# A change to a kernel

A Trainium2 kernel in raw Bass for eight cores. Each change is traced through the code before it is run; then its result is given, and at the end why.

## The reference

~~~python
import math
import jax, jax.numpy as jnp
from jax import lax
import numpy as np
D_MODEL = 2048
BATCH = 4
SEQ = 2048
DEPTH = 1
DA_HEADS = 8
DA_HEAD_DIM = 64
D_ATTN = DA_HEADS * 2 * DA_HEAD_DIM
ROPE_THETA = 500000.0
ROT_DIM = DA_HEAD_DIM // 4
Q_BLOCK = 128
D_CONV = 1024
CONV_WIDTH = 31
NORM_EPS = 1e-6
SUBLN_EPS = 1e-5
LN_EPS = 1e-5
SPLITS = (D_ATTN, D_ATTN, D_ATTN, D_ATTN, 2 * D_CONV, D_CONV, D_MODEL, D_MODEL)
D_IN = D_ATTN * 4 + 2 * D_CONV + D_CONV + 2 * D_MODEL
kernel_name = 'hybrid_diffattn_conformer_gated_merge'
def lambda_init_fn(layer):
    return 0.8 - 0.6 * math.exp(-0.3 * layer)
def rms_norm(x, w, eps):
    xf = x.astype(jnp.float32)
    y = xf * lax.rsqrt(jnp.mean(xf * xf, axis=-1, keepdims=True) + eps)
    return (y * w.astype(jnp.float32)).astype(x.dtype)
def layer_norm(x, g, b, eps):
    xf = x.astype(jnp.float32)
    mu = jnp.mean(xf, axis=-1, keepdims=True)
    xc = xf - mu
    var = jnp.mean(xc * xc, axis=-1, keepdims=True)
    y = xc * lax.rsqrt(var + eps) * g.astype(jnp.float32) + b.astype(jnp.float32)
    return y.astype(x.dtype)
def partial_rotary(x, positions):
    half = ROT_DIM // 2
    inv_freq = ROPE_THETA ** (-jnp.arange(0, ROT_DIM, 2, dtype=jnp.float32) / ROT_DIM)
    ang = positions.astype(jnp.float32)[:, None] * inv_freq[None, :]
    cos = jnp.cos(ang)[None, :, None, None, :]
    sin = jnp.sin(ang)[None, :, None, None, :]
    xf = x.astype(jnp.float32)
    x1 = xf[..., :half]
    x2 = xf[..., half:ROT_DIM]
    r1 = (x1 * cos - x2 * sin).astype(x.dtype)
    r2 = (x2 * cos + x1 * sin).astype(x.dtype)
    return jnp.concatenate([r1, r2, x[..., ROT_DIM:]], axis=-1)
def diff_attention(q, k, v, lam):
    B, S, H, _, d = q.shape
    nb = S // Q_BLOCK
    scale = d ** -0.5
    qb = q.reshape(B, nb, Q_BLOCK, H, 2, d).transpose(1, 0, 2, 3, 4, 5)
    kpos = jnp.arange(S)
    neg = jnp.finfo(jnp.float32).min
    def block(args):
        qblk, i = args
        s = jnp.einsum('bqhcd,bkhcd->bhcqk', qblk, k,
                       preferred_element_type=jnp.float32) * scale
        qpos = i * Q_BLOCK + jnp.arange(Q_BLOCK)
        mask = qpos[:, None] >= kpos[None, :]
        s = jnp.where(mask, s, neg)
        p = jax.nn.softmax(s, axis=-1)
        a = p[:, :, 0] - lam * p[:, :, 1]
        return jnp.einsum('bhqk,bkhe->bqhe', a.astype(v.dtype), v)
    o = lax.map(block, (qb, jnp.arange(nb)))
    return o.transpose(1, 0, 2, 3, 4).reshape(B, S, H, 2 * d)
def causal_depthwise_conv(u, w, b):
    c = u.shape[-1]
    y = lax.conv_general_dilated(
        u, w[:, None, :].astype(u.dtype), window_strides=(1,),
        padding=[(CONV_WIDTH - 1, 0)], dimension_numbers=('NWC', 'WIO', 'NWC'),
        feature_group_count=c)
    return y + b.astype(u.dtype)
def setup_inputs(seed: int = 0) -> dict:
    key = jax.random.key(seed)
    ks = jax.random.split(key, 20)
    f32 = jnp.float32
    L = DEPTH
    def nrm(k, shape, scale):
        return jax.random.normal(k, shape, f32) * scale
    return {
        'x': jax.random.normal(ks[0], (BATCH, SEQ, D_MODEL), f32),
        'norm_pre_w': 1.0 + nrm(ks[1], (L, D_MODEL), 0.01),
        'w_in': nrm(ks[2], (L, D_MODEL, D_IN), D_MODEL ** -0.5),
        'lambda_q1': nrm(ks[3], (L, DA_HEAD_DIM), 0.1),
        'lambda_k1': nrm(ks[4], (L, DA_HEAD_DIM), 0.1),
        'lambda_q2': nrm(ks[5], (L, DA_HEAD_DIM), 0.1),
        'lambda_k2': nrm(ks[6], (L, DA_HEAD_DIM), 0.1),
        'subln_w': 1.0 + nrm(ks[7], (L, 2 * DA_HEAD_DIM), 0.01),
        'w_o_attn': nrm(ks[8], (L, D_ATTN, D_MODEL), D_ATTN ** -0.5),
        'b_glu': nrm(ks[9], (L, 2 * D_CONV), 0.01),
        'w_dw': nrm(ks[10], (L, CONV_WIDTH, D_CONV), CONV_WIDTH ** -0.5),
        'b_dw': nrm(ks[11], (L, D_CONV), 0.01),
        'ln_g': 1.0 + nrm(ks[12], (L, D_CONV), 0.01),
        'ln_b': nrm(ks[13], (L, D_CONV), 0.01),
        'w_pw2': nrm(ks[14], (L, D_CONV, D_MODEL), D_CONV ** -0.5),
        'b_pw2': nrm(ks[15], (L, D_MODEL), 0.01),
        'w_out': nrm(ks[16], (L, D_MODEL, D_MODEL), D_MODEL ** -0.5),
        'norm_post_w': 1.0 + nrm(ks[17], (L, D_MODEL), 0.01),
    }
def reference(x, norm_pre_w, w_in, lambda_q1, lambda_k1, lambda_q2, lambda_k2, subln_w,
              w_o_attn, b_glu, w_dw, b_dw, ln_g, ln_b, w_pw2, b_pw2, w_out, norm_post_w):
    B, S, _ = x.shape
    positions = jnp.arange(S)
    split_points = [int(p) for p in np.cumsum(SPLITS)[:-1]]
    for l in range(DEPTH):
        h = rms_norm(x, norm_pre_w[l], NORM_EPS)
        proj = h @ w_in[l]
        q, k, v, z_a, u_glu, z_c, ga, gc = jnp.split(proj, split_points, axis=-1)
        q = partial_rotary(q.reshape(B, S, DA_HEADS, 2, DA_HEAD_DIM), positions)
        k = partial_rotary(k.reshape(B, S, DA_HEADS, 2, DA_HEAD_DIM), positions)
        v = v.reshape(B, S, DA_HEADS, 2 * DA_HEAD_DIM)
        lam_init = lambda_init_fn(l)
        lam = (jnp.exp(jnp.sum(lambda_q1[l].astype(jnp.float32) * lambda_k1[l].astype(jnp.float32)))
               - jnp.exp(jnp.sum(lambda_q2[l].astype(jnp.float32) * lambda_k2[l].astype(jnp.float32)))
               + lam_init)
        o = diff_attention(q, k, v, lam)
        o = rms_norm(o, subln_w[l], SUBLN_EPS) * (1.0 - lam_init)
        o = o.reshape(B, S, D_ATTN) * jax.nn.silu(z_a)
        y_attn = o @ w_o_attn[l]
        u = u_glu + b_glu[l]
        u = u[..., :D_CONV] * jax.nn.sigmoid(u[..., D_CONV:])
        u = causal_depthwise_conv(u, w_dw[l], b_dw[l])
        u = layer_norm(u, ln_g[l], ln_b[l], LN_EPS)
        u = jax.nn.silu(u) * jax.nn.silu(z_c)
        y_conv = u @ w_pw2[l] + b_pw2[l]
        m = jax.nn.sigmoid(ga) * y_attn + jax.nn.sigmoid(gc) * y_conv
        out = m @ w_out[l]
        x = x + rms_norm(out, norm_post_w[l], NORM_EPS)
    return x
~~~

## The kernel

This version passes the check below. Parts that the changes do not touch are left out, as marked.

~~~python
import math
from contextlib import ExitStack
import numpy as np
import ml_dtypes
import concourse.bass as bass
import concourse.mybir as mybir
from concourse.bass_utils import run_bass_kernel_spmd
F32 = mybir.dt.float32
BF16 = mybir.dt.bfloat16
I32 = mybir.dt.int32
AF = mybir.ActivationFunctionType
ALU = mybir.AluOpType
AX = mybir.AxisListType
D = 2048
S = 2048
# ... lines 16 to 23 left out
class Trk:
    ENG = ('pe', 'act', 'dve', 'pool', 'sp')
# ... lines 26 to 37 left out
    def _wait(self, e, key, val):
        if self.seen[e].get(key, 0) >= val:
            return
        if key == e and val > self.cnt[e]:
            return
        self.seen[e][key] = val
        self.prog[e].append(('wait', key, val))
# ... lines 45 to 58 left out
    def _record(self, tok, reads, writes):
        for r in reads:
            lst = self.readers.setdefault(r, [])
            for i, (k, v) in enumerate(lst):
                if k == tok[0]:
                    lst[i] = (k, max(v, tok[1]))
                    break
            else:
                lst.append(tok)
        for w in writes:
            self.lastw[w] = tok
            self.readers[w] = []
    def op(self, e, fn, reads=(), writes=(), sig=True):
        self._deps(e, reads, writes)
        if sig:
            self.cnt[e] += 1
            tok = (e, self.cnt[e])
            if e == 'pe':
                self.pe_dirty = False
        else:
            tok = (e, self.cnt[e] + 1)
            if e == 'pe':
                self.pe_dirty = True
        self.prog[e].append(('op', fn, sig))
        self._record(tok, reads, writes)
        return tok
    def dma(self, e, out, in_, reads=(), writes=(), key=None):
        assert key is not None
        if key not in self.dsem:
            self.dsem[key] = self.es.enter_context(self.nc.semaphore("d%d" % len(self.dsem)))
        self._deps(e, reads, writes)
        self.dcnt[key] = self.dcnt.get(key, 0) + 16
        self.prog[e].append(('dma', (out, in_), key))
        tok = (key, self.dcnt[key])
        self._record(tok, reads, writes)
        return tok
    def handover(self, olds, news):
        best = {}
        for o in olds:
            tk = self.lastw.get(o)
            toks = list(self.readers.get(o, ()))
            if tk is not None:
                toks.append(tk)
# ... lines 102 to 147 left out
def emit(nc, half_d, progs):
# ... lines 149 to 156 left out
    with nc.Block() as block:
# ... lines 158 to 170 left out
        def _(eng):
            run('sp', eng)
# ... lines 173 to 184 left out
P_GLU, P_ZA, P_Q0, P_Q, P_K0, P_K, P_F = 0, 8, 12, 13, 16, 17, 28
# ... lines 186 to 189 left out
class Half:
    def __init__(self, half):
        self.half = half
        if half == 0:
# ... lines 194 to 198 left out
            self.fill = ((('v', 1), ('z', 0, 1)), (('v', 2), ('z', 2)), (('z', 3), ('v', 3), ('z', 4)), (('z', 5, 6, 7),))
        else:
# ... lines 201 to 205 left out
            self.fill = ((('v', 1), ('z', 0)), (('z', 1), ('v', 2)), (('z', 2, 3), ('v', 3)), (('z', 4, 5, 6, 7),))
# ... lines 207 to 213 left out
    def steps(self):
        out = []
        for si, (q0, nq) in enumerate(self.slots):
            t0 = self.first // 128 + q0
            lst = []
            if nq == 2:
                lst.append([(t0, 0, 256, 0, True), (t0 + 1, 128, 128, 256, True)])
                lst += [[(k, 0, 256, 0, False), (k + 1, 0, 256, 256, False)] for k in range(0, t0, 2)]
            else:
                r = t0 % 4
                ent = [(t0 - r + i, 0, 128, 128 * i, False) for i in range(r)] + [(t0, 0, 128, 128 * r, True)]
                lst.append(ent)
                lst += [[(k + i, 0, 128, 128 * i, False) for i in range(4)] for k in range(0, t0 - r, 4)]
            for n, ent in enumerate(lst):
                out.append((si, q0, nq, ent, n == 0, n == len(lst) - 1))
        return out
def build():
# ... lines 231 to 234 left out
    io = {"xf": dram("xf", [S * D], F32),
          "xr": dram("xr", [1152, D], F32),
          "wp": dram("wp", [44, 128, 4096], F32),
          "wop": dram("wop", [8, 128, 4096], F32),
# ... lines 239 to 245 left out
          "usc": dram("usc", [8, 128, 1184], BF16, kind="Internal"),
# ... lines 247 to 249 left out
    with es:
        ps = es.enter_context(nc.psum_tensor("ps", [128, 4096], F32))[:, :]
# ... lines 252 to 254 left out
        for half in range(2):
            with ExitStack() as mem:
                t = Trk(nc, es, sem, dsem)
                program(nc, t, Half(half), io, ps, mem)
                progs.append(t)
# ... lines 260 to 262 left out
    def __init__(self, base, at=0):
        self.base, self.at = base, at
# ... lines 265 to 275 left out
def program(nc, t, H, io, ps, mem):
    NO, NH, NU, NX, HALO, NT, NK = H.no, H.nh, H.nu, H.nx, H.halo, H.nt, H.nk
    XM, FM = max(n for _, n in H.xg), max(n for _, n in H.fg)
    NG = len(H.fg)
# ... lines 280 to 282 left out
    def sb(name, cols, dt):
        return mem.enter_context(nc.sbuf_tensor("%s%d" % (name, half), [128, cols], dt))[:, :]
    hTo_a = sb("hTo", 16 * NH, BF16)
    hTx_a = sb("hTx", 16 * NX, BF16) if NX else None
    wring = sb("wring", 16384, BF16)
    zoz_a = sb("zoz", NT * 1024, BF16)
    uT_a = sb("uT", 8 * NU, BF16)
# ... lines 290 to 295 left out
    hTo = hTo_a.rearrange("p (a n) -> p a n", a=16)
    hTx = hTx_a.rearrange("p (a n) -> p a n", a=16) if NX else None
# ... lines 298 to 326 left out
    def bank(b, n=512, off=0):
        return ps[:, 512 * b + off:512 * b + off + n]
# ... lines 329 to 332 left out
    Sx = m.f32(NX) if NX else None
    So_end = m.at
    u4 = m.bf(4 * NU).rearrange("p (j n) -> p j n", j=4)
# ... lines 336 to 338 left out
    dgx = [md.f32(128) for k in range(9)] if NX else []
    mq = Bump(r1, So_end)
    xsq = [mq.f32(4 * XM) for k in range(2)]
    m.at = max(m.at, mq.at)
# ... lines 343 to 350 left out
    xso = [m.f32(4 * 160).rearrange("p (a n) -> p a n", a=4) for k in range(4)] if NX else []
    Rx = Bump(r1, rx_at).f32(NX) if NX else None
# ... lines 353 to 378 left out
    if not NX:
# ... lines 380 to 385 left out
    if NX:
        m2 = Bump(hTx_a)
        ozT = m2.bf(8 * NO).rearrange("p (h n) -> p h n", h=8)
        wopb = [m2.bf(4096).rearrange("p (w a n) -> p w a n", w=2, a=8) for k in range(2)]
    else:
        ozT = m.bf(8 * NO).rearrange("p (h n) -> p h n", h=8)
        wopb = [b.bf(4096).rearrange("p (w a n) -> p w a n", w=2, a=8) for b in (m, mo)]
    mi = Bump(zoz_a)
    xs.append(mi.f32(4 * XM))
# ... lines 395 to 402 left out
    def load_panel(k, slot):
        dst = wring[:, 4096 * slot:4096 * (slot + 1)]
        for c in range(4):
            t.dma('pool', dst[:, 1024 * c:1024 * (c + 1)], io["wp"][k, :, 1024 * c:1024 * (c + 1)],
                  writes=[('W', slot, c)], key=('Wk', slot, c))
    loaded = set()
    def load_upto(k):
        for n in range(k + 1):
            if n < P_F and n not in loaded:
                loaded.add(n)
                load_panel(n, n % 4)
# ... lines 414 to 418 left out
    t.dma('act', cfs[:, 0:CF_N], io["cf"], writes=['cf'], key='cf')
    t.dma('act', cbs, io["cb"], writes=['cb'], key='cb')
# ... lines 421 to 452 left out
    def piece(base, c, n, q, k):
        at = (base + c) * D + 512 * n * q
        return io["xf"][at:at + 512 * n].rearrange("(p a n) -> p a n", p=128, a=4)
    def x_load(idx):
        g, q = divmod(idx, 4)
        c, n = H.xg[g]
        t.dma('sp', xs[idx % 8][:, :, 0:n], piece(0, c, n, q, idx), writes=[('xs', idx % 8)], key=('xs', idx % 8))
    def xt_load(idx):
        g, q = divmod(idx, 4)
        c, n = H.xtg[g]
        t.dma('sp', xso[idx % 4], piece(NH, c, n, q, idx), writes=[('xso', idx % 4)], key=('xso', idx % 4))
# ... lines 464 to 478 left out
    def own_half(idx):
        g, q = divmod(idx, 4)
        c, n = H.xg[g]
        x_half(xs[idx % 8][:, :, 0:n], ('xs', idx % 8), q, n, hTo[:, 4 * q:4 * q + 4, c:c + n], ('hTo', g, q))
# ... lines 483 to 500 left out
    def halo_copy():
        t.op('dve', lambda e: e.tensor_copy(out=hTx[:, :, NX - 32:NX], in_=hTo[:, :, 0:32]), reads=[('hTo', 0, q) for q in range(4)],
             writes=[('hTx', 7, q) for q in range(4)])
        t.op('dve', lambda e: e.tensor_copy(out=Sx[:, NX - 32:NX], in_=So[:, 0:32]), reads=[('So', 0)], writes=[('Sx', 7)])
    own_res = [('hTo', g, q) for g in range(3) for q in range(4)]
    oth_res = [('hTx', k, q) for k in range(8) for q in range(4)] if NX else []
    own_r = [('R1', g) for g in range(3)]
    def sum_cols(srcs, rd):
        for i, sv in enumerate(srcs):
            t.op('pe', lambda e, i=i, sv=sv: e.matmul(bank(6, 1, i), lhsT=sv, rhs=onesf[:, 0:1], start=True, stop=True),
                 reads=['onesf'] + rd, writes=[('ps', 6)], sig=(i == len(srcs) - 1))
# ... lines 512 to 514 left out
    def own_sums(g):
        sum_cols([So[:, c:c + 128] for c in tiles_of(g)], [('So', g)])
    def own_roots(g):
        rsqrt(rgrp[:, g, :], bank(6, 3), 3, 1024.0 / D, 1e-6, [('ps', 6)], [('rgrp', g)])
# ... lines 519 to 521 left out
    def own_factors(g):
        c0, n = H.xg[g]
        for i, c in enumerate(tiles_of(g)):
            t.op('pe', lambda e, i=i, c=c: e.matmul(bank(7, 128, c - c0), lhsT=onesf, rhs=dg[i], start=True, stop=True),
                 reads=['onesf', ('dg', i)], writes=[('ps', 7)])
        t.op('act', lambda e: e.activation(out=R1[:, c0:c0 + n], in_=bank(7, n), func=AF.Copy), reads=[('ps', 7)], writes=[('R1', g)])
    def own_cols():
        sum_cols([So[:, HALO + 128 * i:HALO + 128 * i + 128] for i in range(NT)], [('So', g) for g in range(3)])
        rsqrt(rcol[:, NX // 128:NK], bank(6, NT), NT, 1024.0 / D, 1e-6, [('ps', 6)], ['rcolo'])
    def oth_sums():
        sum_cols([Sx[:, 128 * i:128 * i + 128] for i in range(9)], [('Sx', k) for k in range(8)])
        rsqrt(rcol[:, 0:9], bank(6, 9), 9, 1024.0 / D, 1e-6, [('ps', 6)], ['rcolx'])
    def oth_factors():
        for i in range(9):
            t.op('dve', lambda e, i=i: e.tensor_scalar(out=dgx[i], in0=ident, scalar1=rcol[:, i:i + 1], scalar2=1024.0, op0=ALU.mult, op1=ALU.mult),
                 reads=['cb', 'rcolx'], writes=[('dgx', i)])
    def oth_spread():
        for g in range(3):
            b = 7 - g
            for i in range(3):
                t.op('pe', lambda e, i=i, g=g, b=b: e.matmul(bank(b, 128, 128 * i), lhsT=onesf, rhs=dgx[3 * g + i], start=True, stop=True),
                     reads=['onesf', ('dgx', 3 * g + i)], writes=[('ps', b)], sig=(i == 2))
            t.op('act', lambda e, g=g, b=b: e.activation(out=Rx[:, 384 * g:384 * g + 384], in_=bank(b, 384), func=AF.Copy),
                 reads=[('ps', b)], writes=[('Rx', g)])
    gbase = {}
    gcnt = [0, 0]
    def glu_mm(cc, g, base=None, quart=False, mid=None, spare=None):
        w, rw = panel(P_GLU + cc)
        c, n = H.xg[g]
        if base is None:
            base = 2 * (gcnt[0] % 2)
            gcnt[0] += 1
        gbase[cc, g] = base
        step = 4 if quart else 16
        for k, (d0, x) in enumerate((d0, x) for d0 in range(0, 16, step) for x in (1, 0)):
            for dc in range(d0, d0 + step):
                t.op('pe', lambda e, dc=dc, x=x: e.matmul(
                    bank(base + x, n), lhsT=w[:, dc, 128 * x:128 * x + 128], rhs=hTo[:, dc, c:c + n],
                    start=(dc == 0), stop=(dc == 15)), reads=[rw[dc // 4], ('hTo', g, dc // 4)], writes=[('ps', base + x)], sig=(dc == 15))
            if mid and k == (3 if quart else 0):
                mid()
            if spare and k in (1, 3, 5):
                spare()
    def glu_ev(cc, g):
        par = gcnt[1] % 2
        gcnt[1] += 1
        base = gbase[cc, g]
        c, n = H.xg[g]
        Rg = R1[:, c:c + n]
        tgv, tav = tg_b[par][:, 0:n], ta[par][:, 0:n]
        u0 = c + 32 - HALO
        t.op('dve', lambda e: e.tensor_tensor(out=tgv, in0=bank(base + 1, n), in1=Rg, op=ALU.mult),
             reads=[('ps', base + 1), ('R1', g)], writes=[('tg', par)])
        t.op('act', lambda e: e.activation(out=tgv, in_=tgv, func=AF.Sigmoid, bias=bglu[:, 8 + cc:9 + cc]),
             reads=[('tg', par), 'cf'], writes=[('tg', par)])
        t.op('dve', lambda e: e.tensor_tensor(out=tav, in0=bank(base, n), in1=Rg, op=ALU.mult),
             reads=[('ps', base), ('R1', g)], writes=[('ta', par)])
        t.op('dve', lambda e: e.scalar_tensor_tensor(out=uT[:, cc, u0:u0 + n], in0=tav, scalar=bglu[:, cc:cc + 1],
                                                     in1=tgv, op0=ALU.add, op1=ALU.mult),
             reads=[('ta', par), ('tg', par), 'cf'], writes=[('uT', cc, g)])
        if g == 2:
            t.dma('sp', io["usc"][cc, :, 0:NU], uT[:, cc, :], reads=[('uT', cc, k) for k in range(3)] + ['uT0'], writes=[('usc', cc)], key=('usc', cc))
# ... lines 584 to 590 stand in the diff
        t.op('dve', lambda e: e.tensor_tensor(
            out=wdg[cc % 2], in0=p32.unsqueeze(1).to_broadcast([128, 32, 32]),
            in1=w4v[:, cc, :].unsqueeze(2).to_broadcast([128, 32, 32]), op=ALU.mult),
            reads=['cb', 'cw'], writes=[('wdg', cc % 2)])
    ccnt = [0]
    def conv(cc):
        rd = [('wdg', cc % 2)] + [('u4', i) for i in range(4)]
        for th, (c, n) in enumerate(H.fg):
            b = 4 + ccnt[0] % 2
            ccnt[0] += 1
            for q in range(8):
                for j in range(4):
                    t.op('pe', lambda e, q=q, j=j, c=c, n=n, b=b: e.matmul(
                        ps[32 * j:32 * j + 32, 512 * b:512 * b + n], lhsT=wdg[cc % 2][:, j * 8 + q, :],
                        rhs=u4[:, j, c + 1 + 4 * q:c + 1 + 4 * q + n], start=(q == 0), stop=(q == 7)),
                        reads=rd, writes=[('ps', b)], sig=(q == 7 and j == 3))
            hc = slice(c, c + n)
            yv = ysq[:, 0:n]
            t.op('act', lambda e, b=b, hc=hc, n=n: e.activation(out=yT[:, cc, hc], in_=bank(b, n), func=AF.Identity, bias=bdw[:, cc:cc + 1]),
                 reads=[('ps', b), 'cf'], writes=[('yT', cc, th)])
            if cc == 0:
                t.op('act', lambda e, hc=hc: e.activation(out=s2[:, hc], in_=yT[:, cc, hc], func=AF.Square),
                     reads=[('yT', cc, th)], writes=[('s2', th)])
            else:
                t.op('act', lambda e, hc=hc, yv=yv: e.activation(out=yv, in_=yT[:, cc, hc], func=AF.Square),
                     reads=[('yT', cc, th)], writes=['ysq'])
                a0, an = (yT[:, 0, hc], ('yT', 0, th)) if cc == 1 else (s1[:, hc], ('s1', th))
                t.op('dve', lambda e, hc=hc, a0=a0: e.tensor_tensor(out=s1[:, hc], in0=a0, in1=yT[:, cc, hc], op=ALU.add),
                     reads=[an, ('yT', cc, th)], writes=[('s1', th)])
                t.op('dve', lambda e, hc=hc, yv=yv: e.tensor_tensor(out=s2[:, hc], in0=s2[:, hc], in1=yv, op=ALU.add),
                     reads=[('s2', th), 'ysq'], writes=[('s2', th)])
    all_s1 = [('s1', g) for g in range(NG)]
    all_s2 = [('s2', g) for g in range(NG)]
    def stats():
        for k, sv, nm in ((0, s1, 's1'), (1, s2, 's2')):
            for th, (c, n) in enumerate(H.fg):
                b = 2 + NG * k + th
                t.op('pe', lambda e, b=b, sv=sv, c=c, n=n: e.matmul(bank(b, n), lhsT=onesf, rhs=sv[:, c:c + n], start=True, stop=True),
                     reads=['onesf', (nm, th)], writes=[('ps', b)])
        def banks(b):
            return ps[:, 512 * b:512 * (b + NG)].rearrange("p (g n) -> p g n", g=NG)[:, :, 0:FM]
        def grp(v):
            return v.rearrange("p (g n) -> p g n", g=NG)
        t.op('act', lambda e: e.activation(out=grp(s1), in_=banks(2), func=AF.Copy), reads=[('ps', 2 + k) for k in range(NG)], writes=all_s1)
        t.op('dve', lambda e: e.tensor_tensor(out=s2, in0=s1, in1=s1, op=ALU.mult), reads=all_s1, writes=all_s2)
        t.op('dve', lambda e: e.tensor_tensor(out=grp(s2), in0=banks(2 + NG), in1=grp(s2), op=ALU.subtract),
             reads=[('ps', 2 + NG + k) for k in range(NG)] + all_s2, writes=all_s2)
        t.op('act', lambda e: e.activation(out=s2, in_=s2, func=AF.Sqrt, bias=eps5), reads=all_s2 + ['eps5'], writes=all_s2)
    def stats_end():
        t.op('dve', lambda e: e.reciprocal(out=s2, in_=s2), reads=all_s2, writes=all_s2)
    def ln_epi(cc):
        yn = [('yT', cc, g) for g in range(NG)]
        t.op('dve', lambda e: e.tensor_tensor(out=yT[:, cc, :], in0=yT[:, cc, :], in1=s1, op=ALU.subtract), reads=yn + all_s1, writes=yn)
        t.op('dve', lambda e: e.tensor_tensor(out=yT[:, cc, :], in0=yT[:, cc, :], in1=s2, op=ALU.mult), reads=yn + all_s2, writes=yn)
        t.op('act', lambda e: e.activation(out=uT[:, cc, 32:NU], in_=yT[:, cc, :], func=AF.Silu, scale=lng[:, cc:cc + 1], bias=lnb[:, cc:cc + 1]),
             reads=yn + ['cf'], writes=[('uT', cc, g) for g in range(3)] + [('u2T', cc, g) for g in range(NG)])
    class Banks:
        def __init__(self, ids):
            self.ids, self.n = ids, 0
        def take(self):
            self.n += 1
            return self.ids[(self.n - 1) % len(self.ids)]
    def tok_tile(kt):
        if kt < NX // 128:
            return (lambda dc: hTx[:, dc, 128 * kt:128 * kt + 128]), oth_res
        c = HALO + 128 * kt - NX
        return (lambda dc: hTo[:, dc, c:c + 128]), own_res
    def proj_chunks(pk, tiles, box, banks, evac):
        def pc(c):
# ... lines 660 to 665 left out
            for dc in range(8 * (c % 2), 8 * (c % 2) + 8):
                t.op('pe', lambda e, dc=dc: e.matmul(bank(b, 256, 256 * x), lhsT=get(dc), rhs=w[:, dc, :], start=(dc == 0), stop=(dc == 15)),
                     reads=[box['rw'][dc // 4]] + rd, writes=[('ps', b)], sig=(dc == 15 and x == len(tiles) - 1))
# ... lines 669 to 674 left out
    def za_unit(g, tiles, banks):
        def evac(b):
# ... lines 677 to 679 left out
            i0 = tiles[0] - NX // 128
            for x in range(k):
                t.op('act', lambda e, x=x: e.activation(out=zat[p][:, 256 * x:256 * x + 256], in_=bank(b, 256, 256 * x), func=AF.Silu,
# ... lines 683 to 691 left out
    ksw = io["ks"].rearrange("h (c j d) n -> j (h c) d n", c=2, j=8, d=8)
    qsw = io["qs"].rearrange("h (c j d) n -> j (h c) d n", c=2, j=8, d=8)
    kcnt = [0]
    def moving(g):
        c, n, t0, own = KG[g]
        if own:
            return (lambda dc: hTo[:, dc, c:c + n]), own_res, R1[:, c:c + n], own_r
        return (lambda dc: hTx[:, dc, c:c + n]), oth_res, Rx[:, c:c + n], [('Rx', c // 384)]
    def chunk_mm(pk, ci, g, b):
# ... lines 701 to 703 left out
        for dc in range(16):
            t.op('pe', lambda e, dc=dc: e.matmul(bank(b, n), lhsT=w[:, dc, 128 * ci:128 * ci + 128], rhs=get(dc), start=(dc == 0), stop=(dc == 15)),
                 reads=[rw[dc // 4]] + rd, writes=[('ps', b)], sig=(dc == 15))
    def chunk_out(isq, j, g, fill):
# ... lines 708 to 710 left out
        at = t0 - H.first if isq else t0
        fill(kst[k][:, 0:n], ('kst', k))
        t.dma('sp', (qsw if isq else ksw)[j][:, :, at:at + n], kst[k][:, 0:n], reads=[('kst', k)],
              writes=[('qs' if isq else 'ks', j, g)], key=('kst', k))
    def kq_plain(pk, isq, jp, ci, g, banks):
# ... lines 716 to 719 left out
        chunk_out(isq, 2 * jp + ci, g, lambda o, nm: t.op(
            'dve', lambda e: e.tensor_tensor(out=o, in0=bank(b, n), in1=rv, op=ALU.mult), reads=[('ps', b)] + rn, writes=[nm]))
    def pair2(v, n):
        return v[:, 0:2 * n].rearrange("p (a n) -> p a n", a=2)
    def cs_load(g):
        n = KG[g][1]
        t.dma('sp', csb[:, 0:2 * n], io["cst"][g, :, 0:2 * n], writes=['csb'], key='csb')
# ... lines 727 to 731 left out
    def kq_rope(pk, isq, g, banks):
# ... lines 733 to 737 left out
        for ci in range(2):
            t.op('dve', lambda e, ci=ci: e.tensor_tensor(out=r[ci], in0=bank(bs[ci], n).unsqueeze(1).to_broadcast([128, 2, n]), in1=pair2(crs, n), op=ALU.mult),
# ... lines 740 to 745 left out
    def load_head(h):
        t.dma('sp', KT[h % 2], io["ks"][h, :, 0:128 * NK], reads=[('ks', j, g) for j in range(8) for g in range(len(KG))], writes=[('KT', h % 2)], key=('KT', h % 2))
        t.dma('sp', QT[h % 2], io["qs"][h, :, 0:NO], reads=[('qs', j, g) for j in range(8) for g in range(NG)], writes=[('QT', h % 2)], key=('QT', h % 2))
    vcnt = [0]
    def v_unit(g, tiles, banks):
        slot = g % 2
        def evac(b):
            vcnt[0] += 1
            for x, kt in enumerate(tiles):
                sv = bank(b, 256, 256 * x).rearrange("p (h e) -> p h e", h=2)
# ... lines 756 to 769 left out
    def emit_qk(n):
# ... lines 771 to 775 left out
        for k, (kt, qo, qn, o, masked) in enumerate(ent):
            for c in range(2):
                t.op('pe', lambda e, kt=kt, qo=qo, qn=qn, o=o, c=c: e.matmul(
                    bank(pb + c, qn, o), lhsT=KT[hp][64 * c:64 * c + 64, 128 * kt:128 * kt + 128],
                    rhs=QT[hp][64 * c:64 * c + 64, 128 * q0 + qo:128 * q0 + qo + qn], start=True, stop=True),
                    reads=rd, writes=[('ps', pb + c)], sig=(k == len(ent) - 1 and c == 1))
# ... lines 782 to 786 left out
        for kt, qo, qn, o, masked in ent:
            if masked:
                masks.append((et[:, :, o:o + 128], ('ET', n % 3)))
# ... lines 790 to 796 left out
    def emit_pv(n):
# ... lines 798 to 801 left out
        for i, (kt, sub, o) in enumerate(todo):
            begin = first and sub not in [y[1] for y in todo[:i]]
            final = last and sub not in [y[1] for y in todo[i + 1:]]
            for c in range(2):
                t.op('pe', lambda e, kt=kt, sub=sub, o=o, c=c, begin=begin, final=final: e.matmul(
                    bank(4 + sub, 129, 256 * c), lhsT=et[:, c, o:o + 128], rhs=VA[slot][:, kt, hl, 0:129],
                    start=(begin and c == 0), stop=(final and c == 1)),
                    reads=[('ET', n % 3), ('VA', slot, kt), ('Vone', slot)], writes=[('ps', 4 + sub)],
                    sig=c == 1 and (i == len(todo) - 1 or final))
# ... lines 811 to 834 left out
    def finalize(h, si, q0, nq):
# ... lines 836 to 850 left out
        def late(q, key, cost, e):
            q.append((key, ready, cost, e))
# ... lines 853 to 899 left out
    def oz_turns(h, banks):
        def turn(i0, i1):
# ... lines 902 to 904 left out
            for i in range(i0, i1):
                t.op('pe', lambda e, i=i: e.transpose(out=bank_bf(b)[:, 128 * (i - i0):128 * (i - i0) + 128], in_=zoz[:, i, 128 * h:128 * h + 128],
                                                      identity=ident),
                     reads=[('oz', i, h), 'cb'], writes=[('ps', b)], sig=(i == i1 - 1))
# ... lines 909 to 915 left out
    def zc_pieces(cc, g, banks):
        box = {}
        c0, n = H.fg[g]
        def pc(c):
# ... lines 920 to 922 left out
            b, w = box['b'], box['w']
            get, rd, rv, rn = moving(g)
            for dc in range(4 * c, 4 * c + 4):
                t.op('pe', lambda e, dc=dc: e.matmul(bank(b, n), lhsT=w[:, dc, 128 * (cc % 2):128 * (cc % 2) + 128], rhs=get(dc),
                                                     start=(dc == 0), stop=(dc == 15)),
                     reads=[box['rw'][dc // 4]] + rd, writes=[('ps', b)], sig=(dc == 15))
            if c == 3:
                p = g % 2
                uv = uT[:, cc, 32 + c0:32 + c0 + n]
                zv, sv = zt[p][:, 0:n], zs[:, 0:n]
                run_zlate(True)
                t.op('dve', lambda e: e.tensor_tensor(out=zv, in0=bank(b, n), in1=rv, op=ALU.mult), reads=[('ps', b)] + rn, writes=[('zt', p)])
                spent('dve', 0.6)
                t.op('pool', lambda e: e.tensor_tensor(out=zw[p][:, 0:n], in0=uv, in1=zv, op=ALU.mult),
                     reads=[('zt', p), ('u2T', cc, g)], writes=[('zw', p)])
                def tanh():
                    t.op('act', lambda e: e.activation(out=sv, in_=zv, func=AF.Tanh, scale=0.5), reads=[('zt', p)], writes=['zs'])
                def prods():
                    t.op('dve', lambda e: e.scalar_tensor_tensor(out=uv, in0=sv, scalar=1.0, in1=zw[p][:, 0:n], op0=ALU.add, op1=ALU.mult),
                         reads=[('zw', p), 'zs'], writes=[('u2T', cc, g)])
                    spent('dve', 0.6)
                zlate.extend((tanh, prods))
        return [lambda c=c: pc(c) for c in range(4)]
    def wait_for(e, names):
        t._deps(e, names, [])
    def own_run(i):
        own_half(i)
        own_sq(i)
        if i % 4:
            own_sum(i - 1)
        if i % 4 == 3:
            own_sum(i)
    for i in range(4):
        x_load(i)
    wait_for('pool', [('xs', 1)])
    load_upto(0)
    wait_for('sp', [('W', 0, 1)])
    for i in range(4, 8):
        x_load(i)
    wait_for('pool', [('xs', 5)])
    load_upto(1)
    for i in range(4):
        own_run(i)
    wait_for('sp', [('W', 1, 1)])
    for i in range(4):
        x_load(8 + i)
    wait_for('pool', [('xs', 1)])
    load_upto(2)
# ... lines 971 to 980 stand in the diff
    spare(6, 3)
    own_half(4)
    own_half(5)
    own_roots(0)
    own_half(6)
    own_half(7)
    own_sq(4)
    own_sq(5)
    if NX:
        wait_for('sp', [('xs', 2)])
        for i in range(4):
            xt_load(i)
    glu_mm(0, 1, 2, quart=True, spare=lambda: spare(3, 3))
    own_factors(0)
    glu_ev(0, 0)
    own_sum(4)
    own_sq(6)
    own_sum(5)
    own_sq(7)
# ... lines 1000 to 1006 stand in the diff
    own_roots(1)
    own_half(10)
    own_half(11)
    glu_mm(0, 2, 0, quart=True, mid=lambda: own_factors(1))
    glu_ev(0, 1)
    glu_mm(2, 0, 2)
    own_sq(8)
    own_sq(9)
    glu_ev(1, 1)
    own_sum(8)
    own_sq(10)
    own_sum(9)
    own_sq(11)
    glu_mm(2, 1, 4)
    glu_ev(2, 0)
    own_sum(10)
    own_sum(11)
    t.handover([('xs', k) for k in range(7)], all_s1 + all_s2 + [('yT', cc, g) for cc in range(8) for g in range(NG)])
    t.handover([('xsq', k) for k in range(2)], [('wdg', 0), ('wdg', 1), 'ysq'] + [('u4', i) for i in range(4)])
    glu_mm(1, 2, 2, mid=lambda: own_sums(2))
    glu_ev(2, 1)
    own_roots(2)
    glu_mm(2, 2, 4, mid=lambda: own_factors(2))
    glu_ev(0, 2)
    shift_load(0)
    wd_build(0)
    glu_ev(1, 2)
    own_cols()
    if NX:
        halo_copy()
    nx = [0]
    NP = 4 * len(H.xtg)
    def oth_run():
        if nx[0] > 0:
            oth_sum(nx[0] - 1)
            if nx[0] + 3 < NP:
                xt_load(nx[0] + 3)
        if nx[0] < NP:
            oth_half(nx[0])
        nx[0] += 1
    glu_ev(2, 2)
    nc_ = [0]
    def next_conv():
        c = nc_[0]
        nc_[0] += 1
        conv(c)
        if c + 1 < 8:
            shift_load(c + 1)
            wd_build(c + 1)
    for n, (cc, g) in enumerate((cc, g) for cc in range(3, 8) for g in range(3)):
        glu_mm(cc, g)
        if n % 3 == 2:
            next_conv()
        glu_ev(cc, g)
        if NX and n % 3 < 2:
            oth_run()
    t.op('dve', lambda e: e.tensor_scalar(out=sublnw, in0=sublnw, scalar1=1.0 - LAM_INIT, scalar2=None, op0=ALU.mult),
         reads=['cf'], writes=['sublnw'])
    t.op('dve', lambda e: e.tensor_scalar(out=bpw2x, in0=bpw2, scalar1=2.0, scalar2=None, op0=ALU.mult),
# ... lines 1066 to 1072 stand in the diff
        if n in (3, 8, 13):
            next_conv()
        za_unit(g, u, zb)
        if NX and n % 4 < 3:
            oth_run()
    phase0 = [('So', k) for k in range(3)] + [('Sx', k) for k in range(8)] + [('xso', k) for k in range(4)] + [('dgx', k) for k in range(9)]
    phase1 = [('u4', i) for i in range(4)] + [('wdg', 0), ('wdg', 1)] \
        + ['ysq', ('ta', 0), ('ta', 1), ('tg', 0), ('tg', 1), ('zat', 0), ('zat', 1), ('dg', 0), ('dg', 1), ('dg', 2)]
    lnbuf = all_s1 + all_s2 + [('yT', cc, g) for cc in range(8) for g in range(NG)]
    kqbuf = ['csb', 'crs', ('rp', 0), ('rp', 1)] + [('kst', k) for k in range(4)]
    t.handover(phase1, kqbuf)
    cs_load(0)
    stats()
    kb = Banks(list(range(8)))
    epi = [0]
    def next_epi():
        if epi[0] < 8:
            ln_epi(epi[0])
            epi[0] += 1
    for g in range(NG):
        cs_scale(g)
        cs_load(g + 1 if g + 1 < NG else 0)
        kq_rope(P_Q0, True, g, kb)
        if g == 0:
            stats_end()
    qp = [(jp, ci, g) for jp in range(1, 4) for ci in range(2) for g in range(NG)]
    for n, (jp, ci, g) in enumerate(qp):
        kq_plain(P_Q + jp - 1, True, jp, ci, g, kb)
        if NX and nx[0] <= NP:
            oth_run()
        elif n % 4 == 3:
            next_epi()
    if NX:
        assert nx[0] == NP + 1
        oth_sums()
        t.handover([('So', k) for k in range(3)] + [('Sx', k) for k in range(8)], [('dgx', k) for k in range(9)])
        t.handover([('xso', k) for k in range(4)], [('Rx', k) for k in range(3)])
        oth_factors()
    for g in range(len(KG)):
        cs_scale(g)
        if g + 1 < len(KG):
            cs_load(g + 1)
        kq_rope(P_K0, False, g, kb)
        if NX and g == 0:
            oth_spread()
    kp = [(jp, ci, g) for jp in range(1, 4) for ci in range(2) for g in range(len(KG))]
    for n, (jp, ci, g) in enumerate(kp):
        kq_plain(P_K + jp - 1, False, jp, ci, g, kb)
        if n % 2 == 1:
            next_epi()
    assert epi[0] == 8
    attbuf = [('KT', 0), ('KT', 1), ('QT', 0), ('QT', 1), ('Vone', 0), ('Vone', 1)] + [('VA', k, u) for k in range(2) for u in range(NK)] \
        + [('ET', k) for k in range(3)] + [('osb', p, i) for p in range(4) for i in range(NT)] + [('accs', k) for k in range(NA)] + [('zw', 0), ('zw', 1)] \
        + ['t0s', ('zt', 0), ('zt', 1), 'zs']
    t.handover(phase0 + phase1 + lnbuf + kqbuf + [('Rx', k) for k in range(3)], attbuf)
    load_head(0)
    load_head(1)
    lam_setup()
    for k in range(2):
        t.op('dve', lambda e, k=k: e.memset(VA[k][:, :, :, 128:130], 1.0), writes=[('Vone', k)])
# ... lines 1133 to 1138 stand in the diff
    for g in range(4):
# ... lines 1140 to 1145 stand in the diff
                for u in units(0, NK):
                    fill += v_unit(what[1], u, fb)
            else:
# ... lines 1149 to 1158 stand in the diff
        for w in weights:
            assert next(att) == w
            got += w
            upto = min(len(fill), int(round(len(fill) * got / total)))
            while done < upto:
                fill[done]()
                spent('pe', 0.8)
                pump()
                done += 1
        assert done == len(fill)
    for _ in att:
        raise AssertionError
    run_zlate(True)
    while urgent:
# ... lines 1173 to 1192 stand in the diff
        for h in (6, 7):
# ... lines 1194 to 1200 stand in the diff
        wgc = wring[:, 4096 * sc:4096 * (sc + 1)].rearrange("p (a n) -> p a n", a=16)
        cs = slice(128 * ci, 128 * ci + 128)
        c0, n = H.fg[tg]
        b0 = 4 * (it % 2)
        for k, w, slot in ((0, wga, sa), (1, wgc, sc)):
            for dc in range(16):
                t.op('pe', lambda e, dc=dc, k=k, w=w: e.matmul(
                    bank(b0 + k, n), lhsT=w[:, dc, cs], rhs=hTo[:, dc, HALO + c0:HALO + c0 + n], start=(dc == 0), stop=(dc == 15)),
                    reads=[('W', slot, dc // 4)] + own_res, writes=[('ps', b0 + k)], sig=(dc == 15))
        for fc in range(8):
            t.op('pe', lambda e, fc=fc: e.matmul(
                bank(b0 + 3, n), lhsT=wopb[pi % 2][:, 1, fc, cs], rhs=uT[:, fc, 32 + c0:32 + c0 + n], start=(fc == 0), stop=(fc == 7)),
                reads=[('wop', pi % 2)] + [('u2T', c, tg) for c in range(8)], writes=[('ps', b0 + 3)], sig=(fc == 7))
    def merge_tail(it, pi, ci, tg):
        nch = pi * 2 + ci
        cs = slice(128 * ci, 128 * ci + 128)
        c0, n = H.fg[tg]
        b0 = 4 * (it % 2)
        for fc in range(8):
            t.op('pe', lambda e, fc=fc: e.matmul(
                bank(b0 + 2, n), lhsT=wopb[pi % 2][:, 0, fc, cs], rhs=ozT[:, fc, c0:c0 + n], start=(fc == 0), stop=(fc == 7)),
                reads=[('wop', pi % 2)] + ozT_all, writes=[('ps', b0 + 2)], sig=(fc == 7))
        Rg = R1[:, HALO + c0:HALO + c0 + n]
        f1v, f2v, sgav, sgcv = (v[:, 0:n] for v in (f1, f2, sga, sgc))
        for k, sg, nm in ((0, sgav, 'sga'), (1, sgcv, 'sgc')):
            t.op('dve', lambda e, k=k, sg=sg: e.tensor_tensor(out=sg, in0=bank(b0 + k, n), in1=Rg, op=ALU.mult), reads=[('ps', b0 + k)] + own_r, writes=[nm])
            t.op('act', lambda e, sg=sg: e.activation(out=sg, in_=sg, func=AF.Sigmoid), reads=[nm], writes=[nm])
        t.op('dve', lambda e: e.tensor_tensor(out=f1v, in0=bank(b0 + 2, n), in1=sgav, op=ALU.mult), reads=[('ps', b0 + 2), 'sga'], writes=['f1'])
        t.op('dve', lambda e: e.scalar_tensor_tensor(out=f2v, in0=bank(b0 + 3, n), scalar=bpw2x[:, nch:nch + 1], in1=sgcv, op0=ALU.add, op1=ALU.mult),
             reads=[('ps', b0 + 3), 'sgc', 'bpw2x'], writes=['f2'])
        t.op('dve', lambda e: e.scalar_tensor_tensor(out=mT[:, nch, c0:c0 + n], in0=f2v, scalar=0.5, in1=f1v, op0=ALU.mult, op1=ALU.add),
             reads=['f1', 'f2'], writes=[('mT', nch, tg)])
    it = 0
    for pi in range(8):
        for ci in range(2):
            for tg in range(NG):
                if it == 0:
                    merge_head(0, 0, 0, 0)
                    merge_head(1, 0, 0, 1)
                    f_begin()
                elif it > 1:
                    merge_head(it, pi, ci, tg)
                merge_tail(it, pi, ci, tg)
                it += 1
        for n in (2 * pi + 4, 2 * pi + 5):
            if n < 16:
                f_load(n)
        if pi + 2 < 8:
            wop_load(pi + 2)
        if 2 <= pi < 6:
            woutA_load(pi - 2)
        if pi == 6:
# ... lines 1253 to 1258 left out
    t.handover([('u2T', c, g) for c in range(8) for g in range(NG)] + [('uT', c, g) for c in range(8) for g in range(3)], ['junkG', 'wvs'])
    def g_mm(i, npn):
# ... lines 1261 to 1263 left out
        for dc in range(16):
            wsrc = woutA if npn < 2 else woutB
            wres = [('woutA', dc // 4)] if npn < 2 else [('W', dc // 4, c) for c in range(4)]
            t.op('pe', lambda e, dc=dc, wsrc=wsrc: e.matmul(
                bank(b), lhsT=mT[:, dc, i * 128:(i + 1) * 128], rhs=wsrc[:, dc, c0:c0 + 512], start=(dc == 0), stop=(dc == 15)),
                reads=wres + [('mT', dc, tg) for _, tg in mres], writes=[('ps', b)], sig=(dc == 15))
    def g_load(i):
        t.dma('sp', xr[i % 2], io["xr"][128 * i:128 * i + 128, :], writes=[('xr', i % 2)], key=('xr', i % 2))
# ... lines 1272 to 1279 left out
    def g_out(i):
# ... lines 1281 to 1287 left out
        for hh in range(2):
# ... lines 1289 to 1296 left out
            t.dma('sp', io["out"][i * 128:(i + 1) * 128, c0:c0 + 1024], ov, reads=[('ost', par, hh)], key=('out', par, hh))
    def g_last(i):
# ... lines 1299 to 1303 left out
        for k in range(4):
# ... lines 1305 to 1309 left out
            t.op('dve', lambda e, k=k: e.tensor_tensor(out=ov(k), in0=bank(b0 + k), in1=wvs[:, 512 * k:512 * k + 512], op=ALU.mult),
                 reads=[('ps', b0 + k), 'wvs', ('ssq4', k)], writes=[('ol', k)])
        g_root(i, [])
        for k in range(4):
# ... lines 1314 to 1316 left out
            t.dma(('sp', 'act')[k % 2], io["out"][i * 128:(i + 1) * 128, 512 * k:512 * k + 512], ov(k), reads=[('ol', k)], key=('outl', k))
    t.dma('sp', wvs, io["wvec"], writes=['wvs'], key='wvs')
# ... lines 1319 to 1333 left out
    t.wait_all_dma('sp', [('out', p, hh) for p in range(2) for hh in range(2)] + [('outl', k) for k in range(4)])
# ... lines 1335 to 1361 left out
def feature_major(x, groups):
    out = []
    for c, n in groups:
        v = x[c:c + n].reshape(n, 4, 4, 128).transpose(1, 3, 2, 0)
        out.append(np.ascontiguousarray(v).reshape(-1))
    return np.concatenate(out)
def make_in_maps(inputs):
# ... lines 1369 to 1375 left out
    wop = np.ascontiguousarray(np.stack([w_o, w_p]).transpose(3, 2, 0, 1, 4)).reshape(8, 128, 4096)
# ... lines 1377 to 1382 left out
    for core in range(8):
        b = core // 2
        H = Half(core % 2)
# ... lines 1386 to 1395 left out
        maps.append({"half": np.full((1, 1), H.half, np.int32), "xf": xf, "xr": xr, "wp": wp, "wop": wop, "wout": wout,
                     "cf": cf, "cw": cw, "cb": cb, "cst": cst, "wvec": wvec})
    return maps
def kernel(**inputs):
# ... lines 1400 to 1403 left out
    for core in range(8):
        H = Half(core % 2)
        out[core // 2, H.first:H.first + H.no] = np.asarray(res.results[core]["out"], np.float32)[0:H.no]
    return out
~~~

## The check

Each version is built for the chip and then run in the instruction-level simulator with its race detector on. The run must end, and the outputs must be finite and agree with the reference within bounds. A version can fail by a data race, a semaphore race, a deadlock, NaN or inf, wrong values, a read of memory that it has not written, or a refusal by the build. The simulator fills memory that was never written with NaN and refuses most reads of bytes that still belong to an earlier tile. The race detector takes semaphore waits and drains, with what follows from them, as order. Queue order serves between TensorE's matmuls and transposes, except in the row-tile case below; on another engine it does not order a compute instruction's write after an earlier compute instruction's read, whatever the distance. It also counts as data races, when nothing orders them, two engines on one PSUM bank and 32-partition quadrant, reads included; two matmuls from different row tiles of one tiling mode into one bank and quadrant; and two Pool instructions in which different Q7 cores both read or both write the same 16 partitions, the cores being counted from each operand's start partition. A wait on an engine's compute instruction covers its earlier compute instructions. Most reads of SBUF or PSUM bytes last written under another tensor's name are refused, padding included.

## Change 1, to the kernel above

~~~diff
--- before.py
+++ after.py
@@ -584,7 +584,7 @@
     def shift_load(cc):
         v = io["usc"][cc].rearrange("(j c) n -> c j n", j=4)
         for i in range(4):
-            tok = t.dma('sp', u4[32 * i:32 * i + 32, :, 0:NU - 3], v[:, :, i:i + NU - 3], reads=[('usc', cc)], writes=[('u4', i)], key='u4')
+            tok = t.dma('act' if NX and cc else 'sp', u4[32 * i:32 * i + 32, :, 0:NU - 3], v[:, :, i:i + NU - 3], reads=[('usc', cc)], writes=[('u4', i)], key='u4')
         for i in range(4):
             t.lastw[('u4', i)] = tok
     def wd_build(cc):
@@ -971,10 +971,10 @@
     t.dma('sp', cw, io["cw"], writes=['cw'], key='cw')
     if HALO == 0:
         t.op('dve', lambda e: e.memset(uT[:, :, 0:32], 0.0), writes=['uT0'])
-    def spare(k, q):
+    def spare(k, q, b=5):
         for x in range(k):
-            t.op('pe', lambda e: e.matmul(bank(5, 256), lhsT=hTo[:, 4 * q, 0:128], rhs=hTo[:, 4 * q, 0:256], start=True, stop=True),
-                 reads=[('hTo', 0, q)], writes=[('ps', 5)], sig=(x == k - 1))
+            t.op('pe', lambda e: e.matmul(bank(b, 256), lhsT=hTo[:, 4 * q, 0:128], rhs=hTo[:, 4 * q, 0:256], start=True, stop=True),
+                 reads=[('hTo', 0, q)], writes=[('ps', b)], sig=(x == k - 1))
     spare(14, 1)
     glu_mm(0, 0, 0, quart=True)
     own_sums(0)
@@ -1000,7 +1000,10 @@
     glu_mm(1, 0, 0)
     own_sum(6)
     own_sum(7)
-    glu_mm(1, 1, 4, mid=lambda: own_sums(1))
+    def sums1():
+        spare(10, 3, 7)
+        own_sums(1)
+    glu_mm(1, 1, 4, mid=sums1)
     glu_ev(1, 0)
     own_half(8)
     own_half(9)
@@ -1066,7 +1069,7 @@
          reads=['cf'], writes=['bpw2x'])
     t.handover([('xs', 7)], [('oz', i, h) for i in range(NT) for h in range(8)])
     t.handover([('ta', 0), ('ta', 1), ('tg', 0), ('tg', 1)], [('zat', 0), ('zat', 1)])
-    zb = Banks([0, 1, 2, 3])
+    zb = Banks([2, 3, 0, 1])
     own_units = units(NX // 128, NK)
     zu = [(g, u) for g in range(4) for u in own_units]
     for n, (g, u) in enumerate(zu):
@@ -1133,6 +1136,10 @@
     for u in units(0, NK):
         for f in v_unit(0, u, kb):
             f()
+    def f_load(n):
+        load_panel(P_F + n, n % 4)
+    def wop_load(pi):
+        t.dma('pool', wopb[pi % 2].rearrange("p w a n -> p (w a n)"), io["wop"][pi], writes=[('wop', pi % 2)], key=('wop', pi % 2))
     att = att_stream()
     fb = Banks([6, 7])
     per = len(pairs) // 4
@@ -1140,6 +1147,10 @@
         fill = []
         if g == 3:
             t.handover(oth_res + lnbuf + ['cw', ('lj', 0), ('lj', 1)], ozT_all + [('wop', 0)] + ([('wop', 1)] if NX else []))
+            f_load(0)
+            f_load(1)
+            for k in range(2 if NX else 1):
+                wop_load(k)
         turns = [f for h in range(6) for f in oz_turns(h, fb)]
         for what in H.fill[g]:
             if what[0] == 'v':
@@ -1149,10 +1160,14 @@
                 zcu = [(cc, k) for cc in what[1:] for k in range(NG)]
                 for n, (cc, k) in enumerate(zcu):
                     fill += zc_pieces(cc, k, fb)
+                    if (cc, k) == (5, NG - 1):
+                        fill.append(lambda: f_load(2))
                     if g == 3 and n >= 2:
                         for _ in range(-(-len(turns) // (len(zcu) - n))):
                             fill.append(turns.pop(0))
         assert g < 3 or not turns
+        if g == 3:
+            fill.append(lambda: f_load(3))
         weights = [1.0 for pr in pairs[per * g:per * g + per] for y in range(2 if pr[6] else 1)]
         total = sum(weights[:-3])
         done, got = 0, 0.0
@@ -1173,20 +1188,11 @@
         run_first(urgent)
     while lazy:
         run_first(lazy)
-    def f_load(n):
-        load_panel(P_F + n, n % 4)
-    def wop_load(pi):
-        t.dma('pool', wopb[pi % 2].rearrange("p w a n -> p (w a n)"), io["wop"][pi], writes=[('wop', pi % 2)], key=('wop', pi % 2))
     def woutA_load(q4):
         t.dma('pool', woutA[:, 4 * q4:4 * q4 + 4, :].rearrange("p a n -> p (a n)"), io["wout"][q4], writes=[('woutA', q4)], key=('woutA', q4))
     def woutB_load(q4):
         t.dma('pool', wring[:, 4096 * q4:4096 * (q4 + 1)], io["wout"][4 + q4],
               writes=[('W', q4, c) for c in range(4)], key=('woutB', q4))
-    f_load(0)
-    f_load(1)
-    wop_load(0)
-    f_load(2)
-    f_load(3)
     t.handover(attbuf, [('mT', n, g) for n in range(16) for g in range(NG)] + [('woutA', q) for q in range(4)] + [('ost', 1, 0), ('ost', 1, 1)])
     def f_begin():
         tb = Banks([2, 6])
@@ -1194,7 +1200,8 @@
             for f in oz_turns(h, tb):
                 f()
         t.handover([('oz', i, h) for i in range(NT) for h in range(8)], ['sga', 'sgc', 'f1', 'f2'] + ([] if NX else [('wop', 1)]))
-        wop_load(1)
+        if not NX:
+            wop_load(1)
     def merge_head(it, pi, ci, tg):
         sa, sc = (2 * pi) % 4, (2 * pi + 1) % 4
         wga = wring[:, 4096 * sa:4096 * (sa + 1)].rearrange("p (a n) -> p a n", a=16)
~~~

### Trace

1. The hunks, in order.
   - `shift_load`: the four `u4` loads move from `sp` to `act` when `NX and cc`. The semaphore key stays `'u4'`.
   - `spare`: gains a bank argument `b=5`.
   - `sums1`: ten spare matmuls into bank 7, then `own_sums(1)` (bank 6), as `mid` of `glu_mm(1, 1, 4)`.
   - `zb`: bank order 2,3,0,1 instead of 0,1,2,3.
   - `f_load` and `wop_load` are defined before the attention loop.
   - At `g == 3`: `f_load(0)`, `f_load(1)`, then `wop_load(0)`, plus `wop_load(1)` if NX.
   - Fill list: `f_load(2)` after piece `(5, NG - 1)`; `f_load(3)` last.
   - The old loads after attention go; `f_begin` keeps `wop_load(1)` only without NX.

2. `shift_load`, data order. With NX, cc=0 issues on sp, giving `u4` counts 16 to 64. `conv(0)` reads `('u4', i)`; every `lastw` entry was reset to the last token, so PE waits for 64, the full sum of four DMAs. For cc=1, emitted after `conv(0)`, each DMA writes `('u4', i)`, whose reader is PE, so act waits for `conv(0)`. It also reads `('usc', 1)`, written by an sp DMA with its own key, and act must wait on that key. The order comes from semaphores, so leaving the sp queue loses nothing.

3. Could two queues on one semaphore let a wait be met by different increments? Act's increments 65 to 128 come only after the PE signal for `conv(0)`, which came after PE's wait for 64. Trip cc=4 repeats with 257 to 320 behind `conv(3)`; cc=7 reaches 512 behind `conv(6)`. At no point are two batches in flight. The full-count rule for DMA semaphores in the Trainium skill's DMA page is met, since every wait is for a batch's total. The page does not say that one semaphore may not take DMAs from two HWDGE queues; here the waits separate the uses.

4. Can act block itself? Act's wait for `conv(c)` needs PE to finish both bank-4/5 groups, whose evacuations (`AF.Identity`) stand earlier on act. The `usc` store needs `glu_ev(c+1, 2)`. At n=2, c+1=1, and `glu_ev(1, 2)` was emitted before the loop. At n=14, c+1=5, emitted at n=8. The za loop's `shift_load(7)` follows `glu_ev(7, 2)`. Every wait points backwards in emission order, which rules out a cycle.

5. `sums1`. `glu_mm(1, 1, 4)` holds banks 4 and 5; `mid` runs at k=0, after the x=1 pass ended with a signalled dc=15. Default bank 5 would overwrite that finished sum, but the call passes b=7. Bank 7 was last written by `own_factors(0)` and read by act into R1. `writes=[('ps', b)]` makes PE wait for that read. `own_factors(1)` later uses start=True and PE order. The tenth spare signals, so no token is left open. Operands `hTo[:, 12, 0:128]` and `0:256` are bf16 in group 0, already written and declared through `('hTo', 0, 3)`. All output rows use one full row tile. The earlier `spare(14, 1)` and `spare(3, 3)` calls keep bank 5, unchanged.

6. `zb`. Fifteen `glu_mm` calls choose their own base; call 14 takes base 0, so `glu_ev(7, 2)` reads banks 0 and 1. Za now begins in 2 and 3, used by call 13. In either order, PE's write waits on `('ps', b)` readers. Conv stays in 4 and 5.

7. `f_load` slots. The unprinted panel numbering cannot be read, but the fill order gives first uses v0, v1, z0/1, v2, z2/3, v3, z4/5, z6/7 in both halves. If panels 20 to 27 follow that order, slots are 0,1,2,3,0,1,2,3. Is slot 0 or 1 still needed at `g == 3`? z3 and v3 are in the third tuple of both `H.fill` values, and `assert done == len(fill)` ensures they are emitted by then. Slot 2 holds z4/5; `(5, NG - 1)` is its last piece and is in the last tuple for both halves. Slot 3 holds z6/7, freed at the end of fill. In each case the reader tokens of `('W', slot, c)` make Pool wait for PE.

8. Could a late `load_upto` overwrite an f panel? Panels 24 and 25 were already used, hence in `loaded`; later panels 26 and 27 go to slots 2 and 3 before `f_load(2)` and `f_load(3)`. In the merge, pi=0 uses slots 0 and 1 and `f_load(4)` follows its reads. The removed block carried no wait needed elsewhere: the `mT` handover stays.

9. Fill count. Two entries are added; `upto` clamps to `len(fill)`, and the last three weights are excluded from `total`, so the ratio reaches 1 and the assert holds. Each `f_load` entry adds a `spent` figure, which shifts pumping only.

10. `wop_load`, NX. `wopb` lies in `hTx_a` after `ozT`. The handover from `oth_res` names `('wop', 0)` and, for NX, `('wop', 1)`; it precedes both loads. The last `hTx` readers are v3's matmuls, emitted in g=2. Z pieces read own tokens through `moving(g)`. With NX=1152, nine tiles, and NO=896, 7168 + 8192 elements fit in 18432.

11. `wop_load`, no NX. Only slot 0 loads early, and only `('wop', 0)` is in that handover. `wopb[0]` follows `ozT` in bump `m`; lines 380 to 385 that shape `m` are left out, so an overlap with attention buffers cannot be excluded by layout. However, the g=3 handover already gives `ozT` and wop 0 their predecessors there, and `ozT` is itself written by turns during g=3. `wopb[1]` shares `zoz`, and its load stays after the `oz` handover in `f_begin`.

12. Pool queue. The new loads delay later `zw` products but wait only on earlier PE work. They are casting loads, which the Trainium skill's DMA page assigns to GpSimd, as issued.

13. Weighing: no fault was met. The riskiest new access is the early `wop_load(0)` without NX, covered by the handover naming `('wop', 0)`; next are the f panels, covered by the `('W', slot, c)` tokens. The forecast is that this version passes, the unseen layout and panel order being the remaining doubt.

Verdict before the run: it passes the check (chance of passing: 82 in 100).

### Result

The version passed the check. It also gave the right result on a Trainium2 chip.

## Why change 1 passed

A near version gave wrong values:

~~~text
output 0 (4, 2048, 2048): relative error 7.060e-02 (under 2e-2 is asked for); farthest at (1, 1522, 1668): 2.23466157913208 for 0.49212920665740967
~~~

From that version to this one:

~~~diff
--- before.py
+++ after.py
@@ -972,8 +972,8 @@
     if HALO == 0:
         t.op('dve', lambda e: e.memset(uT[:, :, 0:32], 0.0), writes=['uT0'])
-    def spare(k, q):
+    def spare(k, q, b=5):
         for x in range(k):
-            t.op('pe', lambda e: e.matmul(bank(5, 256), lhsT=hTo[:, 4 * q, 0:128], rhs=hTo[:, 4 * q, 0:256], start=True, stop=True),
-                 reads=[('hTo', 0, q)], writes=[('ps', 5)], sig=(x == k - 1))
+            t.op('pe', lambda e: e.matmul(bank(b, 256), lhsT=hTo[:, 4 * q, 0:128], rhs=hTo[:, 4 * q, 0:256], start=True, stop=True),
+                 reads=[('hTo', 0, q)], writes=[('ps', b)], sig=(x == k - 1))
     spare(14, 1)
     glu_mm(0, 0, 0, quart=True)
@@ -1002,5 +1002,5 @@
     own_sum(7)
     def sums1():
-        spare(10, 3)
+        spare(10, 3, 7)
         own_sums(1)
     glu_mm(1, 1, 4, mid=sums1)
~~~

The most fragile place is the run of ten filler matmuls that `sums1` puts inside `glu_mm(1, 1, 4, mid=sums1)`. With `base` 4 and no `quart`, the first pass (x = 1) fills bank 5 with the finished gate sums and signals at `dc == 15`. Then k = 0 calls `mid`, while x = 0 still has to fill bank 4. Bank 5 must stay intact until `glu_ev(1, 1)` multiplies `bank(base + 1, n)` by R1.

`spare(10, 3, 7)` keeps it so: `bank(b, 256)` is now bank 7, outside the pair 4 and 5 and outside bank 6, which `own_sums(1)` uses. `own_factors(1)` later rewrites bank 7 with `start=True`.

The near version called `spare(10, 3)`, fixed to bank 5. Its matmuls used `start=True`, so they overwrote columns 0 to 255 of the gate sums. By the PSUM page of the Trainium skill, a `first_mm` matmul overwrites its output. Both writers are TensorE, so the check's queue-order rule finds no race, and the declared `('ps', 5)` write only made the reader wait for the wrong data.

Finite wrong gates for channel group 1 then pass through convolution and layer norm. That fits the relative error of 7.060e-02; the message names no instruction, but the two versions differ only in the bank that these ten matmuls write.

The trace in hindsight. The forecast was right. Step 5 decided it: it states that the default bank 5 "would overwrite that finished sum" and that the call passes b=7, exactly what the near run shows. Step 12 is false in "wait only on earlier PE work": the handover for `('wop', 0)` includes `lnbuf`, whose `yT`, `s1` and `s2` are accessed by dve and act in `ln_epi`, so the tokens it gathers are not PE's alone. The counts 65 to 128, 257 to 320 and 512, and 7168 + 8192 against 18432, recount correctly. Steps 2 to 4 rest on the unprinted `_deps`; steps 7, 8, 10 and 11 on unprinted panel numbering, `KG`, handover and layout lines. The pass, and the correct chip result, settle those doubts for the runs made.

To carry over. When filler matmuls are put inside another matmul group's emission, check that their PSUM bank holds no finished sum still to be read: where both writers are on one row tile and the reader waits for the filler too, TensorE order leaves such an overwrite free of races, and only the values show it.
